# A change to a kernel

A Trainium2 kernel in raw Bass. Each change is traced through the code before it is run; then its result is given, and at the end why.

## The inputs

From the reference program:

~~~python
D_MODEL = 1024
BATCH = 1
SEQ = 1024
DEPTH = 1
N_BRANCH = 4
BW = 256
EPS = 1e-6
RWKV_HEADS = 4
RWKV_HEAD = BW // RWKV_HEADS
RWKV_DECAY_LORA = 64
RWKV_A_LORA = 64
RWKV_SHIFT_WIDTH = 3 * BW + RWKV_DECAY_LORA + RWKV_A_LORA
RWKV_LN_EPS = 64e-5
HGRN_HEADS = 4
HGRN_EXPAND = BW // HGRN_HEADS
HGRN_VHEAD = BW // HGRN_HEADS
HGRN_CHUNK = 64
RET_HEADS = 4
RET_VHEAD = BW // RET_HEADS
RET_QKHEAD = RET_VHEAD // 2
RET_QK = RET_HEADS * RET_QKHEAD
RET_CHUNK = 128
ROPE_BASE = 10000.0
LRU_BLOCKS = 4
LRU_BLOCK = BW // LRU_BLOCKS
CONV_WIDTH = 4
LRU_C = 8.0
IN_SPLITS = (
    BW, BW, BW, RWKV_DECAY_LORA, RWKV_A_LORA, BW,
    BW, BW, BW, BW,
    RET_QK, RET_QK, BW, BW,
    BW, BW,
    N_BRANCH * D_MODEL,
)
IN_WIDTH = sum(IN_SPLITS)
kernel_name = "hybrid_rwkv7_hgrn2_retnet_rglru_trunk"
~~~

The reference program's inputs, by name, type and shape:

~~~text
x: float32 [1, 1024, 1024]
c: float32 [1, 1024]
norm_g: float32 [1, 1024]
w_mod: float32 [1, 1024, 3072]
b_mod: float32 [1, 3072]
w_in: float32 [1, 1024, 7552]
rwkv_mu: float32 [1, 896]
rwkv_w0: float32 [1, 256]
rwkv_w2: float32 [1, 64, 256]
rwkv_a0: float32 [1, 256]
rwkv_a2: float32 [1, 64, 256]
rwkv_kk: float32 [1, 256]
rwkv_ka: float32 [1, 256]
rwkv_rk: float32 [1, 256]
rwkv_ln_g: float32 [1, 256]
rwkv_ln_b: float32 [1, 256]
hgrn_lb: float32 [1, 256]
hgrn_norm_g: float32 [1, 256]
ret_norm_g: float32 [1, 256]
lru_conv_w: float32 [1, 4, 256]
lru_conv_b: float32 [1, 256]
lru_wa: float32 [1, 4, 64, 64]
lru_ba: float32 [1, 256]
lru_wx: float32 [1, 4, 64, 64]
lru_bx: float32 [1, 256]
lru_lam: float32 [1, 256]
w_branch: float32 [1, 4, 256, 1024]
w_out: float32 [1, 1024, 1024]
final_g: float32 [1024]
~~~

## The kernel

This version passes the check below. Parts that the changes do not touch are left out, as marked.

~~~python
from contextlib import ExitStack
import numpy as np
import concourse.bass as bass
from concourse import mybir
F32 = mybir.dt.float32
F32R = mybir.dt.float32r
ACT = mybir.ActivationFunctionType
ALU = mybir.AluOpType
P = 128
T = 1024
D = 1024
BW = 256
KT = D // P
HALF = 512
NT = T // P
C = 64
# ... lines 17 to 19 left out
LEVELS = (64, 32, 16, 8, 4, 2, 1)
NLOW = 6
AR, AK, AV, AWA, AG = 0, 2, 4, 6, 7
BQ, BF, BI, BG = 9, 11, 13, 15
CQ, CK, CV, CG = 17, 18, 19, 21
DX, DG = 23, 25
MG = 27
PARAMS = (("c", 8), ("norm_g", 8), ("b_mod", 16), ("mu", 7), ("w0", 2), ("a0", 2), ("kk", 2), ("ka", 2),
# ... lines 28 to 34 stand in the diff
        at[name] = (n, n + k)
        n += k
    return at, n
PCOL, NPAR = columns(PARAMS)
# ... lines 39 to 59 left out
def build(nc, ins, out_d):
    x_d, w_mod_d, w_in_d, w_branch_d, w_out_d = (ins[n] for n in ("x", "w_mod", "w_in", "w_branch", "w_out"))
    with ExitStack() as ctx:
        def sb(name, shape, dt=F32):
            return ctx.enter_context(nc.sbuf_tensor(name, shape, dt))
        def sem(name):
            return ctx.enter_context(nc.semaphore(name))
        counts = {}
        def after(s):
            counts[s.name] = counts.get(s.name, 0) + 1
            return counts[s.name]
# ... lines 71 to 111 left out
        s_gates_done = sem("gates_done")
        s_a_tanh = sem("a_tanh")
        s_squares = sem("squares")
        s_head_sums = sem("head_sums")
        s_roots = sem("roots")
        s_rot_done = sem("rot_done")
        s_kz_ready = sem("kz_ready")
# ... lines 119 to 125 stand in the diff
        s_ret_o_ready = sem("ret_o_ready")
        s_ret_o_done = sem("ret_o_done")
        s_a_y_ready = sem("a_y_ready")
        s_a_g_ready = sem("a_g_ready")
# ... lines 130 to 149 left out
        s_a_mean_done = sem("a_mean_done")
        s_a_rk_ready = sem("a_rk_ready")
        s_a_bonus_done = sem("a_bonus_done")
# ... lines 153 to 204 left out
        s_vector_step = sem("vector_step")
# ... lines 206 to 223 left out
        lru_w = sb("lru_w", [P, 4, P])
        small = sb("small", [P, 80])
        bank = [ctx.enter_context(nc.psum_tensor(f"bank{i}", [P, HALF], F32)) for i in range(8)]
        def slot(i):
            return slots[:, i, :]
        def pair(i):
            return slots[:, i:i + 2, :]
        def pc(name, j=0):
            a = PCOL[name][0] + j
            return par[:, a:a + 1]
# ... lines 234 to 236 left out
        def tb(name):
            a, b = TCOL[name]
            return tab[:, a:b]
        def st(a, n):
            return stage[:, a:a + n]
        ident, blockones = tb("ident"), tb("blockones")
# ... lines 243 to 249 left out
        w_mod = [slot(2 + i) for i in range(8)]
        hn_f32 = [st(HALF * i, HALF) for i in range(4)]
        scratch = st(2048, T)
        reset = st(3200, T)
# ... lines 254 to 262 stand in the diff
        b_hat = st(772, 256).rearrange("p (g t) -> p g t", t=C)
        k_hat = st(1028, 256).rearrange("p (g t) -> p g t", t=C)
        b_end = st(1284, 256).rearrange("p (g t) -> p g t", t=C)
        k_end = st(1540, 256).rearrange("p (g t) -> p g t", t=C)
        tm1 = st(1796, 512)
        tm2 = st(2308, 512)
        m_all = st(2820, 1024).rearrange("p (o a j t) -> p o a j t", o=2, a=2, j=2)
        Em = spent[:, 260:516].rearrange("p (g t) -> p g t", t=C)
# ... lines 271 to 274 left out
        UU = st(3844, 256).rearrange("p (h t) -> p h t", h=4)
        Ud = st(4100, 128).rearrange("p (h t) -> p h t", h=4)
        Td = st(4228, 128).rearrange("p (h t) -> p h t", h=4)
        G = st(4356, 128)
# ... lines 279 to 282 left out
        sig = [st(4484 + 512 * n, 512) for n in range(2)]
        dz = [buf.rearrange("p (l j t) -> p l j t", l=9, j=2)
              for buf in (st(0, 9 * 256), slots[:, 4:7, :].rearrange("p a t -> p (a t)")[:, 0:9 * 256])]
        ke_tm = st(2304, 256)
        h_diag = st(2560, 128).rearrange("p (h t) -> p h t", h=4)
        h_p = st(2688, 512).rearrange("p (h t) -> p h t", h=4)
        h_prod = st(3200, 384).rearrange("p (j l t) -> p j l t", j=2, l=NLOW)
        h_s = st(3584, 128)
        h_qe = [st(3712 + 256 * i, 256).rearrange("p (j t) -> p j t", j=2) for i in range(2)]
        b_f = [st(T * j, T) for j in range(2)]
        b_f_raw = [st(2304 + T * j, T) for j in range(2)]
        b_reset = st(4352, T)
        OUT_W = (12, 13, 14, 15, 8, 9, 0, 1)
        def over(name, at, dt=F32):
            return nc.alloc_sbuf_tensor_at(name, [P, T], dt, offset=at)[:, :]
        row = 4 * T
# ... lines 299 to 322 left out
        def _(sp):
# ... lines 324 to 326 left out
            for half in range(2):
                for k in range(KT):
# ... lines 329 to 333 left out
                    src = w_mod_d[0, k * P:(k + 1) * P, 0:2 * D].rearrange("p (g c) -> p g c", g=2)
                    sp.dma_start(w_mod[k].rearrange("p (g c) -> p g c", g=2),
                                 src[:, :, half * HALF:(half + 1) * HALF]).then_inc(s_w_mod_landed[k], 16)
                src = w_in_d[0, half * 512:(half + 1) * 512, DX * P:(DX + 4) * P]
                sp.dma_start(w4_raw[half], src.rearrange("(k p) c -> p k c", p=P)).then_inc(s_w_landed[half], 16)
# ... lines 339 to 341 left out
            for bi, ct in enumerate(BULK):
                if bi < FIRST:
                    continue
                if bi == FIRST:
                    for src, dst in ((ins["tables"][:, P:], tab[:, P:]), (ins["wa2"], wa2[:, :]),
                                     (ins["reset64"], reset)):
                        sp.dma_start(dst, src).then_inc(s_tables_landed, 16)
                    sp.wait_ge(s_lru_w_zero, 1)
                    for g, name in enumerate(("lru_wa", "lru_wx")):
                        for q in range(4):
                            j, r = q // 2, slice(64 * (q % 2), 64 * (q % 2) + 64)
                            sp.dma_start(lru_w[r, 2 * g + j, r], ins[name][0, q, :, :]).then_inc(
                                s_lru_w_landed, 16)
                for p in range(2):
# ... lines 356 to 359 left out
                    src = w_in_d[0, p * 512:(p + 1) * 512, ct * P:(ct + 1) * P]
                    sp.dma_start(w_raw[p][:, :, :], src.rearrange("(k p) c -> p k c", p=P)).then_inc(
                        s_w_landed[p], 16)
                if ct >= MG:
# ... lines 364 to 366 left out
                    src = w_branch_d[0, b, :, m * P:(m + 1) * P]
                    sp.dma_start(w_branch[merge % 2][:, :, :], src.rearrange("(k p) c -> p k c", p=P)).then_inc(
# ... lines 369 to 371 left out
        def _(pool):
            nc.gpsimd.memset(lru_w[:, :, :], 0.0).then_inc(s_lru_w_zero, 1)
# ... lines 374 to 449 left out
        def _(pe):
# ... lines 451 to 544 left out
            def modulation_pieces(half, o):
                ks = range(MOD_DVE[half], KT)
                for k in ks:
                    pe.wait_ge(s_w_mod_landed[k], 16 * (half + 1))
# ... lines 549 to 552 left out
            def modulation(half, o):
                for m in range(8):
                    if m % 4 == 0:
                        pe.wait_ge(s_mod_acc, (MOD_DVE[0] + 1) * half + MOD_DVE[half] + m // 4)
                    last = mm(o[:, m:m + 1], acc[half][:, m * P:(m + 1) * P], ones, start=False, stop=True,
                              skip_group_check=True)
# ... lines 559 to 640 left out
            for j in range(2):
                pe.wait_ge(s_conv_ready, j + 1)
                for g in range(2):
                    for n in range(2):
                        q = 4 + 2 * g + n
                        pe.wait_ge(s_hn_f32_ready, 12)
# ... lines 647 to 654 stand in the diff
            for j in range(2):
                for g in range(2):
                    for n in range(2):
                        if j == 0:
                            pe.wait_ge(s_gates_ready, 4 + 2 * g + n + 1)
                        else:
                            pe.wait_ge(s_gates_ready, 8 + 2 * g + n + 1)
                        r = slice(64 * g, 64 * g + 64)
                        mm(bank[4 + 2 * g + n][:, :], wa2[r, j * P:(j + 1) * P],
# ... lines 664 to 681 stand in the diff
            project(1)
            turn_tile(CV)
            pe.wait_ge(s_roots, 4)
            for n in range(2):
# ... lines 686 to 688 left out
                last.then_inc(s_kz_turned, 1)
            turn_tile(CV + 1)
            pe.wait_ge(s_tm_ready, 4)
            v_c = pair(22).rearrange("p a t -> p (a t)").rearrange("p (i c) -> p i c", i=NT)
# ... lines 693 to 721 stand in the diff
            fill(3)
            pe.wait_ge(s_roots, 8)
            def turn(o, src):
                return pe.transpose(o, src, ident)
            def rwkv_products(i):
                ts = slice(i * P, (i + 1) * P)
# ... lines 728 to 731 left out
                turn(bank[4][:, 0:128], slot(12)[:, ts])
                turn(bank[4][:, 128:256], slot(13)[:, ts])
# ... lines 734 to 739 left out
                for a, src in enumerate((b_hat, k_hat)):
                    for j in range(2):
                        for c in range(2):
                            for par in range(2):
                                r = slice(64 * par, 64 * par + 64)
                                last = mm(bank[6 + par][64 * c:64 * c + 64, (2 * a + j) * P:(2 * a + j + 1) * P],
                                          src[r, 2 * j + c, :], a_r[r, 2 * j + c, :, :], start=True, stop=True)
# ... lines 747 to 749 left out
                for j in range(2):
                    for q in range(4):
                        for par in range(2):
                            r, h32 = slice(64 * par, 64 * par + 64), slice(32 * (q % 2), 32 * (q % 2) + 32)
                            last = mm(bank[4 + par][32 * q:32 * q + 32, j * 32:(j + 1) * 32],
                                      b_hat[r, 2 * j + q // 2, h32], a_r[r, 2 * j + q // 2, 0, h32],
                                      start=True, stop=True, tile_position=(64 * par, 32 * q))
# ... lines 757 to 769 left out
            def rwkv_inverse(i):
                for l in range(1, 5):
                    pe.wait_ge(s_a_x_ready, 6 * i + l)
                    blocks32(lambda h, q, b, o, at: mm(bank[5][q, o], m13(h)[q, b], Td[q, h, :], start=True, stop=True,
                                                       tile_position=at)).then_inc(s_a_v_done, 1)
                    fill(1 if i or l > 1 else 0)
                    pe.wait_ge(s_a_v_ready, 5 * i + l)
                    blocks32(lambda h, q, b, o, at: mm(bank[6][q, o], v_lev[q, h, :], Ud[q, h, :], start=True, stop=True,
                                                       tile_position=at)).then_inc(s_a_dx_done, 1)
# ... lines 779 to 794 left out
                each(lambda h, r, c: mm(bank[4][r, h * C:(h + 1) * C], m24(h)[r, 0:C], tm1[r, h * C:(h + 1) * C], start=True, stop=True)).then_inc(s_a_p_done, 1)
                pe.wait_ge(s_a_x_ready, 6 * i + 6)
                pe.wait_ge(s_a_uu_ready, 2 * i + 2)
                each(lambda h, r, c: mm(bank[6 + c][64 * (h % 2):64 * (h % 2) + 64, (h // 2) * C:(h // 2 + 1) * C], tm1[r, 256 + h * C:256 + (h + 1) * C], UU[r, h, :], start=True, stop=True)).then_inc(s_a_w_done, 1)
                fill(1)
                pe.wait_ge(s_a_p_ready, i + 1)
                each(lambda h, r, c: mm(bank[5][r, h * C:(h + 1) * C], UU[r, h, :], p_sb[r, h * C:(h + 1) * C], start=True, stop=True)).then_inc(s_a_u_done, 1)
            def rwkv_chunk(i, c):
# ... lines 803 to 809 left out
                for h in range(4):
                    r = slice(64 * (h % 2), 64 * (h % 2) + 64)
                    last = mm(bank[6 + h % 2][rc, (h // 2) * C:(h // 2 + 1) * C],
                              w_t[r, c * P + (h // 2) * C:c * P + (h // 2 + 1) * C],
                              G[r, (h // 2) * C:(h // 2 + 1) * C], start=True, stop=True)
# ... lines 815 to 817 left out
                for h in range(4):
                    r = slice(64 * (h % 2), 64 * (h % 2) + 64)
                    last = mm(bank[4][r, (h // 2) * C:(h // 2 + 1) * C], G[r, (h // 2) * C:(h // 2 + 1) * C],
# ... lines 821 to 824 left out
                for h in range(4):
                    r = slice(64 * (h % 2), 64 * (h % 2) + 64)
                    hc = slice(h * C, (h + 1) * C)
                    o = bank[6][r, 256 + (h // 2) * C:256 + (h // 2 + 1) * C]
                    mm(o, u_sb[rc, hc], m13(h)[rc, C:2 * C], start=True, stop=False, skip_group_check=True)
                    last = mm(o, tm1[rc, hc], m24(h)[rc, C:2 * C], start=False, stop=True, skip_group_check=True)
                last.then_inc(s_a_y_done, 1)
                for h in range(4):
                    r = slice(64 * (h % 2), 64 * (h % 2) + 64)
                    hc = slice(h * C, (h + 1) * C)
                    o = bank[5][r, (h // 2) * C:(h // 2 + 1) * C]
                    mm(o, tm2[rc, hc], u_sb[rc, hc], start=True, stop=False, skip_group_check=True)
                    last = mm(o, tm2[rc, 256 + h * C:256 + (h + 1) * C], tm1[rc, hc], start=False, stop=True,
                              skip_group_check=True)
                last.then_inc(s_a_gnew_done, 1)
                fill(1 if c == 0 else 4)
            for i in range(NT):
                rwkv_products(i)
                rwkv_inverse(i)
                rwkv_chunk(i, 0)
                rwkv_chunk(i, 1)
            project(4)
            pe.wait_ge(s_a_y_ready, 16)
# ... lines 848 to 855 stand in the diff
            project_part(1)
            for j in range(2):
# ... lines 858 to 865 stand in the diff
            project_part(0)
            project_part(1)
            turn_tile(BI + 1)
            project_part(2)
            project_part(3)
            project(3)
            v_b = pair(8).rearrange("p a t -> p (a t)").rearrange("p (i c) -> p i c", i=NT)
# ... lines 873 to 875 left out
            for i in range(NT):
                ts = slice(i * P, (i + 1) * P)
# ... lines 878 to 890 left out
                for j in range(2):
                    for nb in (0, 2):
                        for hh, r in enumerate(halves):
                            c0 = 256 + j * 32
                            mm(bank[6 + hh][32 * nb:32 * nb + 32, c0:c0 + 32], zd[r, 1, j, 32 * nb:32 * nb + 32],
                               zd[r, 1, j, 32 * nb + 32:32 * nb + 64], start=True, stop=True,
                               tile_position=(64 * hh, 32 * nb))
                for j in range(2):
                    if j == 1:
                        fill(1)
                    for l in range(NLOW):
                        for nb in range(4):
                            for hh, r in enumerate(halves):
# ... lines 904 to 910 left out
                                last = mm(bank[4 + hh][32 * nb:32 * nb + 32, c0:c0 + 32], lhs, rhs, start=True,
                                          stop=True, tile_position=(64 * hh, 32 * nb))
# ... lines 913 to 916 left out
                for h in range(4):
                    j, r = h // 2, slice(64 * (h % 2), 64 * (h % 2) + 64)
                    mm(bank[7][r, j * P:(j + 1) * P], h_s[r, j * 64:j * 64 + 64], h_qe[i % 2][r, j, :], start=(j == 0),
                       stop=False, skip_group_check=True)
                for h in range(4):
                    j, r = h // 2, slice(64 * (h % 2), 64 * (h % 2) + 64)
                    last = mm(bank[7][r, j * P:(j + 1) * P], v_b[:, i, 64 * h:64 * h + 64], h_p[:, h, :],
                              start=False, stop=True, skip_group_check=True)
# ... lines 925 to 929 left out
                    last = mm(bank[4][r, 384 + j * 64:448 + j * 64], ke_tm[:, hc], v_b[:, i, hc], start=True, stop=True)
                last.then_inc(s_b_snew_done, 1)
                fill(5 if i + 1 < NT else 2)
            pe.wait_ge(s_b_s_ready, 17)
# ... lines 934 to 941 stand in the diff
            pe.wait_ge(s_ones2_ready, 1)
            for n in range(2):
                mm(bank[4 + n][:, :], ones2, slot(3)[:, n * HALF:(n + 1) * HALF], start=True, stop=True).then_inc(s_gate_done, 1)
            fill(10)
            def out_products(tt, n, ks):
                for k in ks:
                    for q, (m, w) in enumerate(((merged_hi, out_w_hi), (merged_lo, out_w_hi), (merged_hi, out_w_lo))):
                        last = mm(bank[(2 * tt + n) % 8][:, :], m[tt % 2][:, k * P:(k + 1) * P],
                                  w[k][:, n * HALF:(n + 1) * HALF], start=(k == 2 and q == 0),
# ... lines 951 to 961 left out
            for tt in range(1, NT):
# ... lines 963 to 969 left out
        def _(act):
            act.dma_start(ident, ins["tables"][:, 0:P]).then_inc(s_ident_landed, 16)
            def halves(n):
                return slice(n * HALF, (n + 1) * HALF)
# ... lines 974 to 976 left out
            def squares_of_x(n):
# ... lines 978 to 982 left out
                half = slice(4 * n, 4 * n + 4)
                nc.scalar.activation(rs[:, half], ssq[:, half], ACT.Sqrt, scale=1.0 / D, bias=pc("eps"))\
# ... lines 985 to 1031 left out
            def evac(count):
                for _ in range(count):
# ... lines 1034 to 1036 left out
                    for n in range(2):
                        act.wait_ge(s_proj_done, 2 * bi + n + 1)
                        src = bank[banks[n]][:, :]
                        if ct in (BF, BF + 1):
                            nc.scalar.activation(b_f_raw[ct - BF][:, halves(n)], src, ACT.Copy).then_inc(s_evac, 1)
# ... lines 1042 to 1069 left out
            for j in range(2):
                for g, bias in enumerate(("ba", "bx")):
                    for n in range(2):
                        act.wait_ge(s_gates_done, 4 * j + 2 * g + n + 1)
                        dst = slot(j) if g == 0 else slot(14 + j)
                        nc.scalar.activation(dst[:, halves(n)], bank[4 + 2 * g + n][:, :], ACT.Sigmoid,
                                             bias=pc(bias, j)).then_inc(s_gates_ready, 1)
# ... lines 1077 to 1095 left out
            for j in range(2):
                for g, bias in enumerate(("w0", "a0")):
                    for n in range(2):
                        act.wait_ge(s_gates_done, 8 + 4 * j + 2 * g + n + 1)
                        dst = slot(j) if g == 0 else slot(14 + j)
                        nc.scalar.activation(dst[:, halves(n)], bank[4 + 2 * g + n][:, :], ACT.Sigmoid,
                                             bias=pc(bias, j)).then_inc(s_gates_ready, 1)
# ... lines 1103 to 1114 left out
            for j in range(2):
                for n in range(2):
                    act.wait_ge(s_head_sums, 2 * j + n + 1)
# ... lines 1118 to 1138 left out
            def squares(src, tmp):
                for j in range(2):
                    nc.scalar.activation(slot(tmp + j), slot(src + j), ACT.Square).then_inc(s_squares, 1)
                    act.wait_ge(s_squares, after(s_squares))
            def roots(tmp, turn, scale, eps):
                for j in range(2):
                    act.wait_ge(s_head_sums, 4 * turn + 2 * j + 2)
                    for n in range(2):
                        nc.scalar.activation(slot(tmp + j)[:, halves(n)], bank[4 + 2 * j + n][:, :],
                                             ACT.Sqrt, scale=scale, bias=pc(eps)).then_inc(s_roots, 1)
                        act.wait_ge(s_roots, after(s_roots))
            def decays(i):
                ts = slice(i * P, (i + 1) * P)
# ... lines 1152 to 1167 left out
            for i in range(NT):
# ... lines 1169 to 1178 left out
                for b in range(2):
                    nc.scalar.activation(UU[:, :, 32 * b:32 * b + 32], Ud, ACT.Copy,
                                         scale=tb("half")[:, b:b + 1]).then_inc(s_a_uu_ready, 1)
# ... lines 1182 to 1221 left out
            act.wait_ge(s_a_bonus_done, 4)
# ... lines 1223 to 1274 left out
            for n in range(2):
                for j in range(2):
                    act.wait_ge(s_head_sums, 12 + 2 * n + j + 1)
                    nc.scalar.activation(slot(12 + j)[:, halves(n)], bank[4 + 2 * j + n][:, :], ACT.Sqrt,
                                         scale=1.0 / 64, bias=pc("eps")).then_inc(s_roots, 1)
# ... lines 1280 to 1330 left out
        def _(dve):
# ... lines 1332 to 1346 left out
            def accumulate(half, k):
                dve.wait_ge(s_w_mod_landed[k], 16 * (half + 1))
                if k == 0:
                    nc.vector.tensor_scalar(acc[half], w_mod[0], cond[:, 0:1], None, MUL).then_inc(s_mod_acc, 1)
# ... lines 1351 to 1357 left out
            def gains(half, o):
                b_mod, ks = pcs("b_mod"), slice(4 * half, 4 * half + 4)
                dve.wait_ge(s_mod_done, half + 1)
# ... lines 1361 to 1382 left out
            def root_inverse(half):
                ks = slice(4 * half, 4 * half + 4)
                dve.wait_ge(s_x_rms, half + 1)
# ... lines 1386 to 1440 left out
            for j in range(2):
                dve.wait_ge(s_evac, FIRST + j + 1)
                x, y = slot(j), slot(4 + j)
                nc.vector.tensor_scalar(y, x, pc("conv_w", 6 + j), pc("conv_b", j), MUL, ADD).then_inc(s_vector_step, 1)
# ... lines 1445 to 1478 left out
            for q, s in enumerate((8, 9, 10, 11, 12, 13, 16)):
# ... lines 1480 to 1485 left out
                nc.vector.scalar_tensor_tensor(out=u, in0=d, scalar=pc("mu", q), in1=u, op0=MUL, op1=ADD)\
                    .then_inc(s_a_mixed, 1)
                dve.wait_ge(s_a_mixed, after(s_a_mixed))
            for j in range(2):
                nc.vector.tensor_scalar(slot(4 + j), slot(10 + j), pc("kk", j), None, MUL).then_inc(s_a_kk_ready, 1)
                dve.wait_ge(s_a_kk_ready, after(s_a_kk_ready))
            for j in range(2):
                dve.wait_ge(s_gates_ready, 8 + 4 * (j + 1))
                a, k, ld = slot(14 + j), slot(10 + j), slot(j)
                nc.vector.tensor_scalar(slot(22 + j), a, 1.0, pc("ka", j), SUB, MUL).then_inc(s_vector_step, 1)
# ... lines 1496 to 1499 left out
                nc.vector.tensor_scalar(ld, ld, float(-np.exp(-0.5)), None, MUL).then_inc(s_vector_step, 1)
# ... lines 1501 to 1507 left out
            for q in range(2):
                for n in range(2):
                    dve.wait_ge(s_rot_done, 2 * q + n + 1)
# ... lines 1511 to 1520 left out
            def over_chunks(name):
                return tb(name).unsqueeze(1).to_broadcast([P, NT, P])
            nc.vector.tensor_tensor(by_chunk(slot(17)), by_chunk(slot(21)), over_chunks("zeta"), MUL)\
                .then_inc(s_kz_ready, 1)
            dve.wait_ge(s_kz_ready, after(s_kz_ready))
            nc.vector.tensor_tensor(by_chunk(slot(16)), by_chunk(slot(20)), over_chunks("xi"), MUL)\
                .then_inc(s_vector_step, 1)
# ... lines 1528 to 1543 stand in the diff
                nc.vector.tensor_scalar(n, n, 1e-12, None, MAX).then_inc(s_vector_step, 1)
                dve.wait_ge(s_vector_step, after(s_vector_step))
                nc.vector.reciprocal(n, n).then_inc(s_vector_step, 1)
                dve.wait_ge(s_vector_step, after(s_vector_step))
                nc.vector.scalar_tensor_tensor(out=kk, in0=kk, scalar=-1.0, in1=n, op0=MUL, op1=MUL)\
# ... lines 1549 to 1569 stand in the diff
                    nc.vector.scalar_tensor_tensor(out=slot(14 + i), in0=slot(4 + i), scalar=-1.0,
                                                   in1=slot(14 + i), op0=MUL, op1=MUL).then_inc(s_vector_step, 1)
                    dve.wait_ge(s_vector_step, after(s_vector_step))
            def normed(o, tmp, turn, gain, g, final):
                for j in range(2):
# ... lines 1575 to 1579 left out
                    nc.vector.scalar_tensor_tensor(out=slot(g + j), in0=slot(o + j), scalar=pc(gain, j),
# ... lines 1581 to 1609 left out
            def prep(i):
                tsl = slice(i * P, (i + 1) * P)
                def four(s):
                    return pair(s)[:, :, tsl].rearrange("p j (c t) -> p j c t", t=C)
# ... lines 1614 to 1633 left out
            for i in range(NT):
# ... lines 1635 to 1646 left out
                for par in range(2):
                    dve.wait_ge(s_a_a_done, 2 * i + par + 1)
                    nc.vector.tensor_tensor(heads_of(Ud, par),
                                            bank[4 + par][:, 0:64].rearrange("p (j t) -> p j t", j=2),
                                            small_table(tb("up1"), 2), MUL).then_inc(s_vector_step, 1)
                after(s_vector_step)
                dve.wait_ge(s_vector_step, after(s_vector_step))
                nc.vector.tensor_tensor(Ud, Ud, small_table(tb("eye"), 4), ADD).then_inc(s_vector_step, 1)
# ... lines 1655 to 1661 left out
                        nc.vector.tensor_tensor(v_lev, v_new, small_table(tb("lev")[:, 32 * l - 32:32 * l], 4), MUL)\
# ... lines 1663 to 1720 left out
            for j in range(2):
                for n in range(2):
                    dve.wait_ge(s_a_mean_done, 2 * j + n + 1)
# ... lines 1724 to 1750 left out
            for j in range(2):
# ... lines 1752 to 1757 left out
                nc.vector.tensor_scalar(y, y, pc("ln_g", j), pc("ln_b", j), MUL, ADD).then_inc(s_vector_step, 1)
                dve.wait_ge(s_vector_step, after(s_vector_step))
                for n in range(2):
                    dve.wait_ge(s_a_bonus_done, 2 * j + n + 1)
# ... lines 1762 to 1795 left out
            low = tb("low").rearrange("p (l t) -> p l t", l=NLOW)
            hd4 = h_diag.rearrange("p (j o) t -> p j o t", o=2)
            for i in range(NT):
                dve.wait_ge(s_b_scores_done, i + 1)
                for hh in range(2):
                    for j in range(2):
                        nc.vector.tensor_tensor(h_prod[:, j],
                                                bank[4 + hh][:, j * 192:(j + 1) * 192].rearrange( "p (l t) -> p l t", l=NLOW),
                                                low, MUL).then_inc(s_vector_step, 1)
# ... lines 1805 to 1824 left out
            dve.wait_ge(s_b_o_ready, NT)
# ... lines 1826 to 1873 left out
            for i in range(NT):
# ... lines 1875 to 1884 left out
                if i + 2 < NT:
# ... lines 1886 to 1893 left out
def shape_tables():
    f = np.float32
    p = np.arange(P)
    t = {}
    t["ident"] = np.eye(P)
    t["blockones"] = (p[:, None] // 64 == p[None, :] // 64)
    perm = np.zeros((P, P))
    for m in range(P):
        if m % 32 < 16:
            perm[m + 16, m] = -1
        else:
            perm[m - 16, m] = 1
    t["perm"] = perm
    lg = np.log1p(-np.exp2(-5.0 - np.arange(4)))
    head = p // 32
    i = np.arange(P)
    t["xi"] = np.exp(lg[head][:, None] * (i[None] + 1.0))
    t["zeta"] = np.exp(lg[head][:, None] * (P - 1 - i[None])) * RET_SCALE
    rel = i[None, :] - i[:, None]
    t["decay"] = np.concatenate([np.where(rel >= 0, np.exp(lg[h] * np.maximum(rel, 0)), 0) * RET_SCALE
                                 for h in range(4)], 1)
    ks, qs = p[:, None] % 32, np.arange(32)[None]
    low = [(ks // (2 * l) == qs // (2 * l)) & (ks % (2 * l) < l) & (qs % (2 * l) >= l) for l in LEVELS[2:]]
    t["low"] = np.concatenate(low + [ks == qs], 1)
    s, q = p[:, None] % 64, np.arange(64)[None]
    t["m_rwkv"] = np.concatenate([s < q, s <= q], 1)
    s, q = p[:, None] % 32, np.arange(32)[None]
    t["lev"] = np.concatenate([(s // (2 * l) == q // (2 * l)) & (s % (2 * l) >= l) & (q % (2 * l) < l)
                               for l in (2, 4, 8, 16)], 1)
# ... lines 1923 to 1929 stand in the diff
    starts = {n: np.broadcast_to((np.arange(T) % n != 0).astype(f), (P, T)) for n in (64, 128)}
    return {"tables": tables, "cos": np.cos(ang).astype(f), "sin": np.sin(ang).astype(f),
            "reset64": starts[64], "reset128": starts[128], "gamma_c": np.exp(lg[head] * P).astype(f)[:, None]}
def kernel(**inputs):
    import concourse.bacc as _bacc
    from concourse.bass_utils import run_bass_kernel_spmd as _run
    a = {k: np.ascontiguousarray(v) for k, v in inputs.items()}
# ... lines 1937 to 1939 left out
    fields = {
# ... lines 1941 to 1945 left out
        "eps": np.full((P, 1), EPS, np.float32), "ln_eps": np.full((P, 1), RWKV_LN_EPS, np.float32),
        "gamma_c": consts["gamma_c"],
    }
    arrays = {
        "x": a["x"], "w_mod": a["w_mod"], "w_in": a["w_in"], "w_branch": a["w_branch"], "w_out": a["w_out"],
        "params": np.concatenate([fields[n] for n, _ in PARAMS], 1), "wa2": np.concatenate([a["rwkv_w2"][0], a["rwkv_a2"][0]], 0),
# ... lines 1952 to 1955 left out
    arrays = {f"in_{n}": np.ascontiguousarray(v) for n, v in arrays.items()}
# ... lines 1957 to 1962 left out
~~~

## The check

Each version is built for the chip and then run in the instruction-level simulator with its race detector on. The run must end, and the outputs must be finite and agree with the reference within bounds. A version can fail by a data race, a semaphore race, a deadlock, NaN or inf, wrong values, a read of memory that it has not written, or a refusal by the build. The simulator fills memory that was never written with NaN and refuses most reads of bytes that still belong to an earlier tile.

## Change 1, to the kernel above

~~~diff
--- before.py
+++ after.py
@@ -28,7 +28,7 @@
           ("rk", 2), ("ln_g", 2), ("ln_b", 2), ("lb", 2), ("hgrn_g", 2), ("ret_g", 2), ("conv_w", 8),
           ("conv_b", 2), ("ba", 2), ("bx", 2), ("lam", 2), ("eps", 1), ("ln_eps", 1), ("gamma_c", 1))
 TABLES = (("ident", 128), ("blockones", 128), ("perm", 128), ("xi", 128), ("zeta", 128), ("decay", 512),
-          ("low", NLOW * 32), ("m_rwkv", 128), ("lev", 4 * 32), ("up1", 32), ("eye", 32), ("half", 2), ("ret_head", 4))
+          ("low", NLOW * 32), ("m_rwkv", 128), ("lev", 4 * 32), ("up1", 32), ("eye", 32), ("half", 2))
 def columns(fields):
     at, n = {}, 0
     for name, k in fields:
@@ -119,7 +119,6 @@
         s_kz_turned = sem("kz_turned")
         s_kz_tm_ready = sem("kz_tm_ready")
         s_ret_r_ready = sem("ret_r_ready")
-        s_ret_q_ready = sem("ret_q_ready")
         s_ret_p_ready = sem("ret_p_ready")
         s_ret_s_done = sem("ret_s_done")
         s_ret_kv_done = sem("ret_kv_done")
@@ -254,9 +253,8 @@
         kz_tm = st(0, T).rearrange("p (i c) -> p i c", c=P)
         rope_tmp = [st(1024, HALF), st(1536, HALF)]
         ret_p = [st(2048 + 512 * i, 512).rearrange("p (h t) -> p h t", h=4) for i in range(2)]
-        ret_r = st(4224, 256)
-        ret_q = [st(4480, 512).rearrange("p (h t) -> p h t", h=4), st(3072, 512).rearrange("p (h t) -> p h t", h=4)]
-        ret_kv = st(3584, 256)
+        ret_r = st(4224, C)
+        ret_kv = [bank[4][:, C * i:C * i + C] for i in range(2)]
         spent = tab[:, TCOL["perm"][0]:TCOL["decay"][1]]
         Ep = [a.rearrange("p (g t) -> p g t", t=65) for a in (st(0, 260), spent[:, 0:260])]
         a_r = st(260, 512).rearrange("p (a g t) -> p g a t", a=2, t=C)
@@ -647,8 +645,10 @@
                         pe.wait_ge(s_hn_hi_ready, 16)
                         if j:
                             pe.wait_ge(s_gates_ready, 2 * g + n + 1)
-                        mm(bank[q][:, :], lru_w[:, 2 * g + j, :], slot(4 + j)[:, n * HALF:(n + 1) * HALF],
-                           start=True, stop=True).then_inc(s_gates_done, 1)
+                        for r in (slice(0, 64), slice(64, 128)):
+                            last = mm(bank[q][r, :], lru_w[r, 2 * g + j, r], slot(4 + j)[r, n * HALF:(n + 1) * HALF],
+                                      start=True, stop=True)
+                        last.then_inc(s_gates_done, 1)
             project(8)
             project_part(0)
             pe.wait_ge(s_a_tanh, 1)
@@ -664,18 +664,24 @@
                            slot(16)[r, n * HALF:(n + 1) * HALF], start=True, stop=True).then_inc(s_gates_done, 1)
                 project_part(1 + j)
             project_part(3)
+            def over_heads(o, src):
+                for r in (slice(0, 64), slice(64, 128)):
+                    last = mm(o[r, :], blockones[r, r], src[r, :], start=True, stop=True)
+                return last
             def head_sums(src, turn):
                 for j in range(2):
                     pe.wait_ge(s_squares, 2 * turn + j + 1)
                     for n in range(2):
-                        mm(bank[4 + 2 * j + n][:, :], blockones,
-                           slot(src + j)[:, n * HALF:(n + 1) * HALF], start=True, stop=True).then_inc(s_head_sums, 1)
+                        over_heads(bank[4 + 2 * j + n], slot(src + j)[:, n * HALF:(n + 1) * HALF]).then_inc(s_head_sums, 1)
             pe.wait_ge(s_gates_ready, 16)
             for q in range(2):
                 pe.wait_ge(s_evac, 2 * (BULK_AT[CQ + q] + 1))
                 for n in range(2):
-                    mm(bank[4 + 2 * q + n][:, :], tb("perm"), slot(20 + q)[:, n * HALF:(n + 1) * HALF],
-                       start=True, stop=True).then_inc(s_rot_done, 1)
+                    for r0 in range(0, P, 32):
+                        r = slice(r0, r0 + 32)
+                        last = mm(bank[4 + 2 * q + n][r, :], tb("perm")[r, r], slot(20 + q)[r, n * HALF:(n + 1) * HALF],
+                                  start=True, stop=True, tile_position=(r0, r0))
+                    last.then_inc(s_rot_done, 1)
             project(1)
             pe.wait_ge(s_kz_ready, 1)
             head_sums(18, 0)
@@ -693,29 +699,36 @@
             pe.wait_ge(s_kz_tm_ready, 2)
             pe.wait_ge(s_ret_r_ready, 1)
             def ret_scores(i):
-                pe.wait_ge(s_ret_q_ready, i + 1)
                 if i >= 2:
                     pe.wait_ge(s_ret_p_ready, i - 1)
-                mm(bank[5 + i % 2][:, :], slot(21)[:, i * P:(i + 1) * P], ret_q[i % 2], start=True, stop=True).then_inc(s_ret_s_done, 1)
+                for h in range(4):
+                    r = slice(32 * h, 32 * h + 32)
+                    last = mm(bank[5 + i % 2][:, h * P:(h + 1) * P], slot(21)[r, i * P:(i + 1) * P],
+                              slot(20)[r, i * P:(i + 1) * P], start=True, stop=True, tile_position=(32 * h, 0))
+                last.then_inc(s_ret_s_done, 1)
             ret_scores(0)
             for i in range(NT):
                 ts = slice(i * P, (i + 1) * P)
                 if i + 1 < NT:
                     ret_scores(i + 1)
-                mm(bank[4][:, 0:256], kz_tm[:, i, :], v_c[:, i, :], start=True, stop=True).then_inc(s_ret_kv_done, 1)
+                for h in range(4):
+                    r = slice(32 * h, 32 * h + 32)
+                    last = mm(ret_kv[i % 2][r, :], kz_tm[:, i, r], v_c[:, i, 64 * h:64 * h + 64], start=True, stop=True,
+                              tile_position=(0, 32 * h))
+                last.then_inc(s_ret_kv_done, 1)
                 project_part(i % 4)
                 pe.wait_ge(s_ret_p_ready, i + 1)
                 if i:
                     pe.wait_ge(s_ret_o_ready, i)
                     pe.wait_ge(s_ret_r_ready, i + 1)
-                for j in range(2):
-                    mm(bank[7][:, j * P:(j + 1) * P], ret_r[:, j * P:(j + 1) * P], slot(16)[:, ts], start=(j == 0),
-                       stop=False, skip_group_check=True)
                 for h in range(4):
                     j = h // 2
-                    last = mm(bank[7][64 * (h % 2):64 * (h % 2) + 64, j * P:(j + 1) * P],
-                              v_c[:, i, 64 * h:64 * h + 64], ret_p[i % 2][:, h, :], start=False, stop=True,
-                              skip_group_check=True)
+                    mm(bank[7][64 * (h % 2):64 * (h % 2) + 64, j * P:(j + 1) * P], v_c[:, i, 64 * h:64 * h + 64],
+                       ret_p[i % 2][:, h, :], start=(j == 0), stop=False, skip_group_check=True)
+                for h in range(4):
+                    j, r = h // 2, slice(32 * h, 32 * h + 32)
+                    last = mm(bank[7][64 * (h % 2):64 * (h % 2) + 64, j * P:(j + 1) * P], ret_r[r, :], slot(16)[r, ts],
+                              start=False, stop=True, skip_group_check=True, tile_position=(32 * h, 64 * (h % 2)))
                 last.then_inc(s_ret_o_done, 1)
             fill(1)
             head_sums(16, 1)
@@ -848,8 +861,7 @@
             pe.wait_ge(s_a_g_ready, 32)
             for j in range(2):
                 for n in range(2):
-                    mm(bank[4 + 2 * j + n][:, :], blockones, slot(4 + j)[:, n * HALF:(n + 1) * HALF],
-                       start=True, stop=True).then_inc(s_a_mean_done, 1)
+                    over_heads(bank[4 + 2 * j + n], slot(4 + j)[:, n * HALF:(n + 1) * HALF]).then_inc(s_a_mean_done, 1)
             project(1)
             head_sums(6, 2)
             project_part(0)
@@ -858,8 +870,7 @@
                 pe.wait_ge(s_a_rk_ready, j + 1)
                 for n in range(2):
                     pe.wait_ge(s_roots, 8 + 2 * j + n + 1)
-                    mm(bank[4 + 2 * j + n][:, :], blockones, slot(8 + j)[:, n * HALF:(n + 1) * HALF],
-                       start=True, stop=True).then_inc(s_a_bonus_done, 1)
+                    over_heads(bank[4 + 2 * j + n], slot(8 + j)[:, n * HALF:(n + 1) * HALF]).then_inc(s_a_bonus_done, 1)
             turn_tile(BI)
             project_part(2)
             project_part(3)
@@ -934,8 +945,7 @@
             for n in range(2):
                 for j in range(2):
                     pe.wait_ge(s_squares, 6 + 2 * n + j + 1)
-                    mm(bank[4 + 2 * j + n][:, :], blockones, slot(12 + j)[:, n * HALF:(n + 1) * HALF],
-                       start=True, stop=True).then_inc(s_head_sums, 1)
+                    over_heads(bank[4 + 2 * j + n], slot(12 + j)[:, n * HALF:(n + 1) * HALF]).then_inc(s_head_sums, 1)
             fill(73)
             pe.wait_ge(s_gate_acc, 8)
             pe.wait_ge(s_roots, 16)
@@ -1528,16 +1538,6 @@
             dve.wait_ge(s_vector_step, after(s_vector_step))
             nc.vector.memset(ret_r, 0.0).then_inc(s_ret_r_ready, 1)
             dve.wait_ge(s_ret_r_ready, after(s_ret_r_ready))
-            heads = tb("ret_head").unsqueeze(2)
-            def ret_mask_q(i):
-                q_all = slot(20)[:, i * P:(i + 1) * P].unsqueeze(1).to_broadcast([P, 4, P])
-                if i >= 2:
-                    dve.wait_ge(s_ret_s_done, i - 1)
-                nc.vector.tensor_tensor(ret_q[i % 2], q_all, heads.to_broadcast([P, 4, P]), MUL)\
-                    .then_inc(s_ret_q_ready, 1)
-                dve.wait_ge(s_ret_q_ready, after(s_ret_q_ready))
-            ret_mask_q(0)
-            ret_mask_q(1)
             for j in range(2):
                 dve.wait_ge(s_roots, 2 * j + 2)
                 n, kk = slot(18 + j), slot(4 + j)
@@ -1549,21 +1549,15 @@
                     .then_inc(s_vector_step, 1)
                 dve.wait_ge(s_vector_step, after(s_vector_step))
             for i in range(NT):
-                dve.wait_ge(s_ret_kv_done, i + 1)
-                nc.vector.tensor_tensor(ret_kv.rearrange("p (h v) -> p h v", h=4),
-                                        bank[4][:, 0:256].rearrange("p (h v) -> p h v", h=4),
-                                        heads.to_broadcast([P, 4, C]), MUL).then_inc(s_vector_step, 1)
-                dve.wait_ge(s_vector_step, after(s_vector_step))
                 if i >= 2:
                     dve.wait_ge(s_ret_o_done, i - 1)
                 dve.wait_ge(s_ret_s_done, i + 1)
                 nc.vector.tensor_tensor(ret_p[i % 2].rearrange("p h t -> p (h t)"), bank[5 + i % 2][:, :],
                                         tb("decay"), MUL).then_inc(s_ret_p_ready, 1)
                 dve.wait_ge(s_ret_p_ready, after(s_ret_p_ready))
-                if i + 2 < NT:
-                    ret_mask_q(i + 2)
+                dve.wait_ge(s_ret_kv_done, i + 1)
                 dve.wait_ge(s_ret_o_done, i + 1)
-                nc.vector.scalar_tensor_tensor(out=ret_r, in0=ret_r, scalar=pc("gamma_c"), in1=ret_kv,
+                nc.vector.scalar_tensor_tensor(out=ret_r, in0=ret_r, scalar=pc("gamma_c"), in1=ret_kv[i % 2],
                                                op0=MUL, op1=ADD).then_inc(s_ret_r_ready, 1)
                 dve.wait_ge(s_ret_r_ready, after(s_ret_r_ready))
                 if i < 2:
@@ -1923,7 +1917,6 @@
     t["up1"] = (s // 2 == q // 2) & (s < q)
     t["eye"] = s == q
     t["half"] = (p[:, None] // 32) % 2 == np.arange(2)[None]
-    t["ret_head"] = head[:, None] == np.arange(4)[None]
     tables = np.concatenate([np.asarray(t[n], f) for n, _ in TABLES], 1)
     inv = (f(1.0) / (f(10000.0) ** np.linspace(0.0, 1.0, 16, dtype=f))).astype(f)
     ang = (inv[p % 32 % 16][:, None] * np.arange(T, dtype=f)[None]).astype(f)
~~~

### Trace

1. Hunks in order.
- `TABLES` and `shape_tables`: `ret_head` goes, from the tail of both.
- `s_ret_q_ready` and `ret_q` go; `ret_r` shrinks to 64 columns; `ret_kv` becomes two 64-column pieces of `bank[4]`, columns 0:64 and 64:128.
- LRU gates: one K=128 matmul becomes two K=64 ones on the diagonal.
- `over_heads` replaces the full `blockones` matmuls at four places; the `perm` product splits into four 32-row tiles.
- RetNet on PE: scores, kv and output are cut per head; the wait on `s_ret_q_ready` goes.
- RetNet on DVE: `ret_mask_q` and the masked copy out of `bank[4]` go; the state update now reads `ret_kv[i % 2]` from PSUM, later in the trip.

2. Tables. `ret_head` was last in `TABLES`, so no other `TCOL` offset moves. Both lists lose it, and the printed uses of it (`heads`) are removed. Widths agree.

3. Diagonal splits. `lru_w` is loaded by DMA only at `lru_w[r, 2 * g + j, r]`, exactly the blocks now read. `blockones` is block diagonal in 64s, and `perm` pairs m with m±16 inside a group of 32, so the dropped parts are zero. Row tile 0 writes partitions 0-63 and row tile 64 writes 64-127 of one bank. Can those two collide? The Trainium skill's PSUM page measures collisions per bank × 32-partition quadrant, and these quadrants differ. The increment sits on the second matmul, and matmuls complete in program order, so it covers the first.

4. Removed q wait. PE used to wait for `s_ret_q_ready` before scores. Does anything now cover `slot(20)` and `slot(21)`? `pe.wait_ge(s_ret_r_ready, 1)` stands before `ret_scores(0)`, and the memset behind it follows DVE's waited writes of `slot(17)` and `slot(16)`, which read those slots. Covered as far as printed.

5. Values of the new form. kv for head h is [32, 64] at partitions 32h, matching `ret_r[r, :]`; `slot(16)[r, ts]` carries the same 32 rows. In `bank[7]`, h=0 starts partitions 0-63 and h=1 partitions 64-127, clearing the bits of the whole bank there. h=2 and 3 then overwrite columns 128:256 with bits clear, and the four state matmuls add. At i=0 `ret_r` is zero. The sums are right. The update has one PSUM tensor input, which VectorE may take.

6. Scores. All four matmuls have different row tiles (32h, 0), and all write partitions 0-127 of `bank[5 + i % 2]`, in disjoint columns. Is that permitted together? The Trainium skill says that software must keep different row tiles off one bank at the same time, and that two such writes to one bank × quadrant raise an error. No wait stands between them. In the output, h=0 and h=2 likewise put row tiles 0 and 64 into partitions 0-63 of `bank[7]`. Elsewhere the code gives row tiles separate banks (`bank[6 + par]`, `bank[4 + hh]`). This is a hazard on the chip; whether the simulator's detector sees PE against PE is not shown.

7. kv against the state update. Old order: DVE read `bank[4]` before its `s_ret_p_ready` increment, and PE waited `pe.wait_ge(s_ret_p_ready, i + 1)` before the next trip's kv write. New order on DVE: `s_ret_p_ready`, then `s_ret_kv_done` i+1, then `s_ret_o_done` i+1, then the read of `ret_kv[i % 2]`.

Trip i=0: after `s_ret_o_done` reaches 1, DVE reads columns 0:64. PE goes to trip 1: `ret_scores(2)` needs `s_ret_p_ready` ≥ 1, already met; then kv writes columns 64:128 of `bank[4]`, partitions 0-127. PE waits for the update, `pe.wait_ge(s_ret_r_ready, i + 1)` with i=1, value 2, only after that write.

So read and write of the same bank and quadrants are unordered. Do the two column pieces save it? The bytes differ, and for the same piece PE has waited: before kv at trip 2, trip 1's wait for `s_ret_r_ready` ≥ 2 covers the read of trip 0. But by the skill's account, TensorE writing and VectorE reading one bank × quadrant collide even at disjoint columns.

Middle trip, i=3: DVE reads columns 64:128 after `s_ret_o_done` 4, while PE may run trip 4's kv into 0:64. Late trip: at i=7 `i + 1 < NT` is false, so kv follows the output matmuls of trip 6 with no scores between, just when DVE starts its read of trip 6. There the overlap is close in time as well.

8. The end of the loop. Trip 7's update reads `bank[4][:, 64:128]` after `s_ret_o_done` 8 and raises `s_ret_r_ready` to 9. Does any printed PE wait ask for 9? The last one asks for 8, at i=7. PE then runs `fill(1)` and `head_sums(16, 1)`, which waits `s_squares` ≥ 3 and writes `bank[4 + 2 * j + n]`: at j=0, n=0 all of `bank[4]`, including those columns. `s_squares` is raised by ScalarE; the lines leading to it, and `fill`, are not printed, so an indirect ordering there cannot be excluded. In the old code the read preceded `s_ret_p_ready` 8, which PE awaited. Here the overlap would be in the very bytes.

9. Remaining places. `s_ret_s_done` still guards `ret_p`, and `s_ret_p_ready` i-1 still frees a score bank before reuse. Every wait has an increment that can arrive: trip i's output needs `s_ret_r_ready` i+1 from trip i-1's update, which needs only `s_ret_o_done` i. No cycle. `ret_r` is memset over its 64 columns before the first read, and kv is written before `s_ret_kv_done`.

10. Weighing. The sums and the counts hold. The fault is the moved PSUM read: DVE on `bank[4]` against PE's next kv write in the same bank and quadrants, with no wait between on any trip from the first, and a likely same-byte overlap after the loop. The row tiles sharing score banks add a second conflict of the same kind. The forecast is a PSUM conflict reported as a data race; the doubt left is whether disjoint columns are judged by bank.

Verdict before the run: it fails with a data race (chance of passing: 22 in 100).

### Result

The version failed with a data race.

~~~text
PsumBankConflict: PSUM bank conflict (core 0): PE WRITE(bank5) and the earlier PE WRITE(bank5) both use PSUM bank 5, partitions 0-31, and nothing orders them: the earlier instruction is PE instruction #937 and engine PE is only synchronized with PE instructions through #936. PSUM collision: two Tensor Engine matmuls from different row tiles (stationary operands at SBUF partitions 0 and 32, tiling mode 32x128) write the same PSUM bank quadrant (partitions 0-127 and 0-127) without ordering. The PE array runs different row tiles of one tiling mode concurrently; on trn2 this is NRT error 1004 (PSUM_COLLISION) at 4 or more fp32 columns per matmul and silently wrong sums at 1-2 columns.
Prior Instruction I-2296 :  PE Matmult wait:S[ret_r_ready]>=1 out=[dt.float32@bank5_set:[[512, 128], [1, 128]]] in=[dt.float32@slots_set+20480:[[24576, 32], [1, 128]], dt.float32@slots_set+21504:[[24576, 32], [1, 128]]] start_tensor_calc=True stop_tensor_calc=True tile_size=(32, 128) tile_position=(0, 0) 
Current Instruction I-2297 :  PE Matmult out=[dt.float32@bank5_set+128:[[512, 128], [1, 128]]] in=[dt.float32@slots_set+806912:[[24576, 32], [1, 128]], dt.float32@slots_set+807936:[[24576, 32], [1, 128]]] start_tensor_calc=True stop_tensor_calc=True tile_size=(32, 128) tile_position=(32, 0) 
~~~

## Trying a fix

Step 6 found this: #937 (I-2296, h=0) and I-2297 (h=1) write bank5 from row tiles 0 and 32, unordered. A repair must order row tiles sharing quadrants, in bank[7] too, and close the `bank[4]` gaps of steps 7 and 8, the latter likely.

~~~diff
--- before.py
+++ after.py
@@ -120,4 +120,5 @@
         s_kz_tm_ready = sem("kz_tm_ready")
         s_ret_r_ready = sem("ret_r_ready")
+        s_ret_row_done = sem("ret_row_done")
         s_ret_p_ready = sem("ret_p_ready")
         s_ret_s_done = sem("ret_s_done")
@@ -706,4 +707,7 @@
                     last = mm(bank[5 + i % 2][:, h * P:(h + 1) * P], slot(21)[r, i * P:(i + 1) * P],
                               slot(20)[r, i * P:(i + 1) * P], start=True, stop=True, tile_position=(32 * h, 0))
+                    if h < 3:
+                        last.then_inc(s_ret_row_done, 1)
+                        pe.wait_ge(s_ret_row_done, after(s_ret_row_done))
                 last.then_inc(s_ret_s_done, 1)
             ret_scores(0)
@@ -712,4 +716,5 @@
                 if i + 1 < NT:
                     ret_scores(i + 1)
+                pe.wait_ge(s_ret_r_ready, i + 1)
                 for h in range(4):
                     r = slice(32 * h, 32 * h + 32)
@@ -721,5 +726,4 @@
                 if i:
                     pe.wait_ge(s_ret_o_ready, i)
-                    pe.wait_ge(s_ret_r_ready, i + 1)
                 for h in range(4):
                     j = h // 2
@@ -730,5 +734,9 @@
                     last = mm(bank[7][64 * (h % 2):64 * (h % 2) + 64, j * P:(j + 1) * P], ret_r[r, :], slot(16)[r, ts],
                               start=False, stop=True, skip_group_check=True, tile_position=(32 * h, 64 * (h % 2)))
+                    if h == 1:
+                        last.then_inc(s_ret_row_done, 1)
+                        pe.wait_ge(s_ret_row_done, after(s_ret_row_done))
                 last.then_inc(s_ret_o_done, 1)
+            pe.wait_ge(s_ret_r_ready, NT + 1)
             fill(1)
             head_sums(16, 1)
~~~

Each score head now waits for the previous one, and output heads 2 and 3 wait for head 1, whose completion covers head 0. The kv write waits for the earlier state update, and the final wait for 9 matches one memset plus eight updates. Those updates need only counts already raised, so no cycle appears. The new semaphore replaces the removed one. Remaining risks are left-out writers of `slot(20)` and the move from full-height to 32-row tiles in `bank[7]`. Chance of passing: 77 in 100.

The patched version passed the check.

The pass confirms that ordering the score row tiles clears the reported conflict; the patched version was not run on a chip. The patch cures the fault. It keeps the per-head cuts but gives up overlap between score heads, and between a kv write and the previous update, so the two `ret_kv` pieces no longer buy any. The waits for `bank[7]` and `bank[4]` were not tested alone, and the one for `NT + 1` rests on left-out lines.

## Why change 1 failed

By the Trainium skill's PSUM page, different row tiles must not write one bank quadrant at the same time, and software must keep them apart; disjoint columns do not help. Before the change, one matmul contracted all 128 rows against the masked `ret_q[i % 2]`, so the scores held no pair of row tiles. A chip would be harmed: the page measured error 1004 at 4 or more fp32 columns, and each head has 128.

The trace in hindsight. The verdict was right with the wrong cause ranked first: step 10 says "The fault is the moved PSUM read", but the run stopped at step 6's row tiles, in `ret_scores(0)`, before any kv write of this loop.

Step 6: "Elsewhere the code gives row tiles separate banks" is too wide; `h_s[r, ...]` puts rows 0-63 and 64-127 both into `bank[7]`, in different quadrants. The result settles its doubt: the detector sees PE against PE.

Step 9: "needs only `s_ret_o_done` i" leaves out the waits on `s_ret_kv_done` and `s_ret_s_done`; PE raises the counts they need before the matching `s_ret_o_done`, so its finding of no cycle stands.

Step 7's conflict follows from printed lines, but no run showed it; the patched version orders it by waiting for `s_ret_r_ready` before the kv write. Step 8, and step 10's "likely same-byte overlap", rest on left-out lines.

To carry over. When a full-height matmul is cut into per-head row tiles, check the output partitions as well as the columns: row tiles of one tiling mode with no ordering between them may share a PSUM bank only where they write different 32-partition quadrants.
